# A change to a kernel

A Trainium2 kernel in raw Bass. Each change is traced through the code before it is run; then its result is given, and at the end why.

## The inputs

From the reference program:

~~~python
D_MODEL = 1024
BATCH = 1
SEQ = 512
DEPTH = 2
DEC_BATCH = 8
DEC_SEQ = 1
PAST_LEN = 2048
PAGE_SIZE = 128
N_A_LAYERS = DEPTH // 2
N_B_LAYERS = DEPTH - N_A_LAYERS
GROUP_CH = 16
N_GROUPS = D_MODEL // GROUP_CH
STATE_P = 64
DT_MIN = 0.001
DT_MAX = 0.1
N_HEADS = 16
HEAD_NOPE = 64
HEAD_ROPE = 32
HEAD_V = 64
KV_RANK = 256
Q_RANK = 384
ROPE_BASE = 10000.0
Q_BLOCK = 128
D_FF = 2816
FFN_RES = 0.5
EPS = 1e-6
NEG_BIG = -1e30
kernel_name = "yoco_s5_mla_macaron_step"
~~~

The reference program's inputs, by name, type and shape:

~~~text
x_prompt: float32 [1, 512, 1024]
x_sample: float32 [8, 1, 1024]
state_s5_re: float32 [1, 8, 64, 64]
state_s5_im: float32 [1, 8, 64, 64]
cache_ckv: float32 [160, 128, 256]
cache_kpe: float32 [160, 128, 32]
page_table: int32 [8, 16]
ffn_norm: float32 [2, 2, 1024]
ffn_w_gate: float32 [2, 2, 1024, 2816]
ffn_w_up: float32 [2, 2, 1024, 2816]
ffn_w_down: float32 [2, 2, 2816, 1024]
mix_norm: float32 [2, 1024]
s5_a_re: float32 [1, 64, 64]
s5_a_im: float32 [1, 64, 64]
s5_log_dt: float32 [1, 64]
s5_b_re: float32 [1, 64, 64, 16]
s5_b_im: float32 [1, 64, 64, 16]
s5_c_re: float32 [1, 64, 16, 64]
s5_c_im: float32 [1, 64, 16, 64]
s5_d: float32 [1, 1024]
s5_w_glu_v: float32 [1, 1024, 1024]
s5_w_glu_g: float32 [1, 1024, 1024]
mla_w_dq: float32 [1, 1024, 384]
mla_q_norm: float32 [1, 384]
mla_w_uq: float32 [1, 384, 16, 96]
mla_qn_norm: float32 [1, 64]
mla_qr_norm: float32 [1, 32]
mla_w_o: float32 [1, 1024, 1024]
kv_in_norm: float32 [1024]
kv_w_dkv: float32 [1024, 288]
kv_c_norm: float32 [256]
kv_kpe_norm: float32 [32]
kv_w_uk: float32 [256, 16, 64]
kv_w_uv: float32 [256, 16, 64]
~~~

## The kernel

This version passes the check below. Parts that the changes do not touch are left out, as marked.

~~~python
import math
from contextlib import ExitStack
import numpy as np
import concourse.bass as bass
from concourse import mybir
F32 = mybir.dt.float32
F32R = mybir.dt.float32r
I32 = mybir.dt.int32
BF16 = mybir.dt.bfloat16
ALU = mybir.AluOpType
ACT = mybir.ActivationFunctionType
AX = mybir.AxisListType
P = 128
D = 1024
KD = D // P
SEQ = 512
NB = 8
TOK = SEQ + NB
QTR = TOK // 4
HALF = TOK // 2
FF = 2816
NF = FF // P
HF = NF // 2
EPS = 1e-6
NG = 64
GC = 16
NS = 64
L = 8
NCH = SEQ // L
NBK = 8
SCAN_T = 4
QP = 4
NPAIR = NG // 2
NH = 16
DN = 64
DR = 32
DQ = DN + DR
DV = 64
R = 256
RT = R // P
QR = 384
QT = QR // P
PAST = 2048
PAGE = 128
NPG = PAST // PAGE
NPOOL = 160
SP_PG = 9
N_SP, N_POOL = 2 * SP_PG - 1, 2 * (NPG - SP_PG) + 1
AHEAD = 5
SCALE = float(DQ) ** -0.5
HP = 32
NQ = P // HP
KB = PAST // NQ
NEG = -1e30
G_FFN = [[0, 8], [16, 24]]
G_MIX = [32, 40]
G_KV, G_Q, G_C, G_D, G_QN, G_QR, G_KPE, G_ROWS = 48, 56, 59, 61, 69, 70, 71, 72
C_ID, C_MASK, C_ROT, C_BD = 0, 128, 256, 384
C_COS, C_SIN = 512, 512 + TOK
C_ST = C_SIN + TOK
C_PAR = C_ST + 64
C_IND = C_PAR + 2
C_INR = C_IND + HP + 2 * (NH // 2 - 1)
C_S32 = C_INR + HP + 4 * (NH // 4 - 1)
C_E4 = C_S32 + HP
C_COLS = C_E4 + NQ
C_GRP, C_ALL = C_COLS, C_COLS + D
S_STEPS = (3, 2, 1, 0)
T_STEPS = ((0, (0,)), (512, (1,)), (896, (2, 3)))
Q_POS = (0, 2, 1, 3)
NQT = 3 * NH // 4
Q_ORDER = [NH // 2 + g for g in range(NH // 4)] + list(range(NH // 2))
NSS = len(S_STEPS)
AFTER_CH = 2 * NPG * (R + DR) - (NQT + 2 * RT) * TOK
XQ = 48
INV2PI = 1.0 / (2.0 * math.pi)
MAGIC = 12582912.0
TWO_PI = (6.28125, 0.0019350051879882812, 3.01991598e-07)
PI_IN = 3.1415925
# ... lines 80 to 106 left out
    def __init__(self):
        self.nk = []
        self.dmas = []
        self.at = {}
    def add(self, name, nk, dmas=1):
        self.at.setdefault(name, len(self.nk))
        self.nk.append(nk)
        self.dmas.append(dmas)
    def arrived(self, n):
        return 16 * sum(self.dmas[m] for m in range(n % 2, n + 1, 2))
def plan():
    s = Slots()
    def ffn(name):
        for _ in range(2 * NF):
            s.add(name, KD)
        for _ in range(2 * KD):
            s.add(name + "d", HF)
# ... lines 124 to 142 left out
    def __init__(self, eng, sem):
        self.eng, self.sem, self.n = eng, sem, 0
    def __call__(self, ins):
        self.n = self.n + 1
        ins.then_inc(self.sem, 1)
        self.eng.wait_ge(self.sem, self.n)
def yoco_step(nc, inp, out):
# ... lines 150 to 153 left out
    with ctx:
        def take(scope, *tensors):
            return [scope.enter_context(nc.sbuf_tensor(*t)) for t in tensors]
        def sem(name):
            return ctx.enter_context(nc.semaphore(name))
# ... lines 159 to 163 left out
        x, sq, ta, tb, cst, gain, cT, kpT, ones, epsc, sd, rstd, rstc, rbc = take(
            ctx, ("x", [P, KD, TOK], F32), ("sq", [P, 2, TOK], F32), ("ta", [P, 2, TOK], F32),
            ("tb", [P, 2, TOK], F32), ("cst", [P, C_COLS], F32), ("gain", [P, G_ROWS], F32),
            ("cT", [P, RT, TOK], F32), ("kpT", [P, TOK], F32), ("ones", [P, P], F32), ("epsc", [P, 1], F32),
            ("sd", [P, 2 * QTR], F32), ("rstd", [P, QTR], F32), ("rstc", [P, 2 * QTR], F32), ("rbc", [P, TOK], F32))
# ... lines 169 to 219 left out
        ps = ctx.enter_context(nc.psum_tensor("ps", [P, 8, 512], F32))
        xsm = tb[:, 0, 0:2 * NPAIR * NB].rearrange("p (r n b) -> p r n b", r=2, n=NPAIR)
        nwt, wsel = (tb[:, i, 0:NB * HP].rearrange("p (b h) -> p b h", b=NB) for i in range(2))
        def prm(j, n=1):
            src, j = (cT[0:NG].rearrange("p r t -> p (r t)"), j) if j < 16 else (kpT[0:NG, :], j - 16)
            return src[:, j * NS:(j + n) * NS]
# ... lines 226 to 241 left out
        g_tr, g_rdy, x_tr, x_upd, sq_rdy, ss_done = (sem(n) for n in ("g_tr", "g_rdy", "x_tr", "x_upd", "sq_rdy", "ss_done"))
# ... lines 243 to 257 left out
            "down", "tile", "copied", "ss", "std", "rstd", "rb", "norm", "rot", "rdy"))
# ... lines 259 to 268 left out
        UPD = {"load": 0, "ffn00": 8, "glu": 16, "ffn01": 24, "ffn10": 32, "wo": 40, "ffn11": 48}
        SQ = {"load": 0, "ffn00": 8, "glu": 16, "ffn01": 24, "c": 32, "kp": 34, "ffn10": 35, "dq": 43, "wo": 46}
        HID = {"ffn00": 0, "ffn01": NF, "ffn10": 2 * NF, "ffn11": 3 * NF}
        NORM = {"ffn00": 1, "s5": 2, "ffn01": 3, "kv": 4, "ckv": 5, "mla": 6, "dq": 7, "ffn11": 8}
        GEN = {"ffn00": 0, "glu": 8, "ffn01": 16, "kv": 24, "ffn10": 32, "mla": 40, "ffn11": XQ + QT}
        GAIN = {"ffn00": G_FFN[0][0], "s5": G_MIX[0], "ffn01": G_FFN[0][1], "kv": G_KV, "ffn10": G_FFN[1][0],
                "mla": G_MIX[1], "ffn11": G_FFN[1][1]}
        NEXT = {"ffn01": "kv", "ffn10": "mla"}
        XN = {"glu": 0, "dq": KD}
        XF = {"glu": 0, "kv": KD - 1, "wo": 2 * (KD - 1)}
        LAYER = {"ffn00": (0, 0), "ffn01": (0, 1), "ffn10": (1, 0), "ffn11": (1, 1)}
        KV = at["kv"]
        DQ0, UQ0, PR0, WO0 = at["dq"], at["uq"], at["quad"], at["wo"]
        def halves(ap):
            return ap.rearrange("p (h t) -> p h t", h=2)
        def banks(b, rows=P):
            return ps[0:rows, b:b + 2, 0:HALF]
        def pieces(cuts, size=QTR):
            got = []
            for t in range(-(-TOK // size)):
                a, e = t * size, min(t * size + size, TOK)
                for n, (lo, hi) in enumerate(cuts):
                    if max(a, lo) < min(e, hi):
                        got.append((t, max(a, lo), min(e, hi), n, max(a, lo) - lo))
            return got
        HALVES, SPLIT = pieces([(0, HALF), (HALF, TOK)]), pieces([(0, SEQ), (SEQ, TOK)])
        def query_cols(par):
            def part(first, width, at_):
                def of_(buf, as_read=False):
                    rows = buf[par][:, 0:QT * 4 * DQ].rearrange("p (k m) -> p k m", k=QT)
                    if as_read:
                        return rows.rearrange("p k (h d) -> p k h d", d=DQ)[:, :, :, first:first + width]
                    return rows[:, :, at_:at_ + 4 * width].rearrange("p k (h d) -> p k h d", d=width)
                return of_
            def rotary(b):
                def of_(buf, as_read=False):
                    rows = buf[par][:, 0:QT * 4 * DQ].rearrange("p (k m) -> p k m", k=QT)
                    if as_read:
                        return rows.rearrange("p k (a b d) -> p k a b d", a=2, b=2)[:, :, :, b, DN:DQ]
                    return rows[:, :, 4 * DN + 2 * b * DR:4 * DN + 2 * (b + 1) * DR].rearrange("p k (a d) -> p k a d", a=2)
                return of_
# ... lines 310 to 313 left out
            def number(b):
                if b < NB:
                    numbers[b] = {g: eng.value_load(pt[0:1, b * NPG + g:b * NPG + g + 1], min_val=0, max_val=NPOOL - 1)
                                  for g in every}
# ... lines 318 to 338 left out
        def prob(i, h, t):
            w = P * (t + 1)
            if i % 2:
                at_ = (1152, 896, 512, 0)[t]
                return pp[:, h, at_:at_ + w]
            buf, at_ = ((sq, 256), (sq, 0), (tb, 0), (ta, 0))[t]
            return buf[:, h, at_:at_ + w]
        def chunk_scan(own, tt, tmp, lo, hi, done=None):
# ... lines 347 to 349 left out
            def advance(dst, src, k, w):
                both = [tmp[:, i, 0:2 * n * w].rearrange("p (r n b) -> p r n b", r=2, n=n) for i in range(2)]
                for i in range(2):
                    got = tt(both[i], mu[:, k, 2 * i:2 * i + 2, lo:hi].unsqueeze(3).to_broadcast([P, 2, n, w]),
                             src[:, i:i + 1, :, :].to_broadcast([P, 2, n, w]), ALU.mult)
                own(got)
                own(tt(both[0], both[0], both[1], ALU.add))
                return tt(dst, dst, both[0], ALU.add)
# ... lines 358 to 371 left out
            def load_x(j):
                sp.dma_start(xin[:, :, 256 * j:256 * j + 256],
                             inp["x_prompt"][0].rearrange("(t p) d -> p t d", p=P)[:, :, 256 * j:256 * j + 256]).then_inc(x_in[j], 16)
            def load(n, par, src, nk, width=P):
                if not (isinstance(n, int) and n < 2):
                    sp.wait_ge(w_lo, n - 1)
                sp.dma_start(raw[par][:, 0:nk * width].rearrange("p (k m) -> p k m", m=width), src).then_inc(w_in[par], 16)
            def ffn(name):
                b, (l, h) = at[name], LAYER[name]
                par = b % 2
                gate = inp["ffn_w_gate"][l, h].rearrange("(k p) f -> p k f", p=P)
                up = inp["ffn_w_up"][l, h].rearrange("(k p) f -> p k f", p=P)
                down = inp["ffn_w_down"][l, h].rearrange("(k p) f -> p k f", p=P)
                def stage1(f, n):
                    load(n, par, gate[:, :, bass.ds(f * P, P)], KD)
                    load(n + 1, 1 - par, up[:, :, bass.ds(f * P, P)], KD)
                if name == "ffn00":
                    load_x(0)
                    load_x(1)
                    load(0, 0, gate[:, :, 0:P], KD)
                    load_x(2)
                    load_x(3)
                    load(1, 1, up[:, :, 0:P], KD)
                else:
                    stage1(0, b)
                with sp.Fori(1, NF) as f:
                    stage1(f, f * 2 + b)
                with sp.Fori(0, KD) as d:
                    for half in range(2):
                        load(d * 2 + (b + 2 * NF + half), (b + half) % 2, down[:, half * HF:half * HF + HF, bass.ds(d * P, P)], HF)
# ... lines 402 to 438 left out
            def load_quad(q):
                n, par = PR0 + q, (PR0 + q) % 2
                sp.wait_ge(w_lo, n - 1)
                for o, src in ((0, ukd), (2 * RT, uvd)):
                    sp.dma_start(raw[par][:, o * P:(o + 2 * RT) * P].rearrange("p (t m) -> p t m", t=RT),
                                 src[:, :, 2 * q * P:2 * (q + 1) * P]).then_inc(w_in[par], 16)
# ... lines 445 to 447 left out
            def query_rows(i):
                for h in range(2):
                    sp.dma_start(qs[0:DN, 2 * (i % 2) + h, :], qq[DN * h:DN * h + DN, i, 0:SEQ]).then_inc(a_qs[i % 2], 16)
                    r0 = DN * h + DR * (i % 2)
                    sp.dma_start(qs[DN:DQ, 2 * (i % 2) + h, :], qq[r0:r0 + DR, NH // 2 + i // 2, 0:SEQ]).then_inc(a_qs[i % 2], 16)
# ... lines 453 to 486 left out
        def _(act):
# ... lines 488 to 497 left out
            def hi(n, par_, width=None):
                if isinstance(n, int) and n >= total:
                    return
                size = slots.nk[n] * P if width is None else width
                act.wait_ge(w_in[par_], slots.arrived(n))
                if n >= 2:
                    act.wait_ge(w_used, n - 1)
                run(wh[par_][:, 0:size], raw[par_][:, 0:size], ACT.Copy).then_inc(w_hi, 1)
            def his(n, width=None):
                hi(n, n % 2, width)
            def his_q(n):
                act.wait_ge(w_in[n % 2], slots.arrived(n))
                act.wait_ge(w_used, n - 1)
                for part in query_cols(n % 2):
                    last = run(part(wh), part(raw, True), ACT.Copy)
                last.then_inc(w_hi, 1)
            def hi_loop(n0, i, step, size):
                par_ = n0 % 2
                act.wait_ge(w_in[par_], i * (8 * step) + slots.arrived(n0))
                act.wait_ge(w_used, i * step + (n0 - 1))
                run(wh[par_][:, 0:size], raw[par_][:, 0:size], ACT.Copy).then_inc(w_hi, 1)
            def square(tick, par_, src, upd):
                act.wait_ge(upd[0], upd[1])
                if not (isinstance(tick, int) and tick < 2):
                    act.wait_ge(ss_done, tick - 1)
                run(sq[0:src.shape[0], par_, 0:TOK], src, ACT.Square).then_inc(sq_rdy, 1)
            def std(tick, width, n):
                act.wait_ge(ss_done, tick)
                run(sd[:, 0:QTR], ps[:, 4, 0:QTR], ACT.Sqrt, bias=epsc[:, 0:1], scale=1.0 / width).then_inc(std_rdy, 1)
            def high(name, k):
                g = GAIN[name]
                run(xh[:, k, :], x[:, k, :], ACT.Copy, scale=gain[:, g + k:g + k + 1]).then_inc(xh_rdy, 1)
            def high_freed(name, stage):
                for k in range(KD - 1):
                    act.wait_ge(x_free, XF[stage] + k + 1)
                    high(name, k)
# ... lines 534 to 543 left out
            def ffn(name):
# ... lines 545 to 555 left out
                def hidden(f, j, hi2, hi3, prev=None):
                    hi2()
                    if prev is not None:
                        prev()
                    act.wait_ge(f_g, f + (F + 1))
                    run(tb[:, j, :], ta[:, j, :], ACT.Sigmoid).then_inc(f_sig, 1)
                    hi3()
                    act.wait_ge(f_h, f + (F + 1))
                    run(hh[:, bass.ds(f, 1), :].rearrange("p a t -> p (a t)"), ta[:, j, :], ACT.Copy).then_inc(f_hi, 1)
                def hidden_at(f, prev=None):
                    hidden(f, f % 2, lambda: his(b + 2 * f + 2), lambda: his(b + 2 * f + 3), prev)
# ... lines 567 to 578 left out
                if S is None:
# ... lines 580 to 584 left out
                    return
                def updated(d, tick, par_, upd):
                    act.wait_ge(x_upd, upd)
                    if name in NEXT:
                        high(NEXT[name], d)
                    src = x[:, d, :] if isinstance(d, int) else x[:, bass.ds(d, 1), :].rearrange("p a t -> p (a t)")
                    square(tick, par_, src, (x_upd, upd))
# ... lines 592 to 604 left out
            def kv_std():
                act.wait_ge(ss_done, SQ["kp"] + 1)
                run(sd[:, 0:QTR], ps[:, 4, 0:QTR], ACT.Sqrt, bias=epsc[:, 0:1], scale=1.0 / R)
                run(sd[:, QTR:2 * QTR], ps[:, 5, 0:QTR], ACT.Sqrt, bias=epsc[:, 0:1], scale=1.0 / DR).then_inc(std_rdy, 1)
            def kv_out():
                act.wait_ge(k_op, 1)
                run(cko[:, :, 0:R], ps[:, 6:8, :].rearrange("p b (t r) -> p (b t) r", t=2), ACT.Copy)
                run(cko[:, :, R:R + DR], ps[:, 4, 0:4 * DR].rearrange("p (t r) -> p t r", t=4), ACT.Copy)
                run(cks[:, :], ps[0:NB, 5, 0:R + DR], ACT.Copy).then_inc(k_oe, 1)
# ... lines 614 to 617 left out
            def chunk_inputs(t):
                act.wait_ge(s_x, t + 1)
                x_ps = ps[:, 2 * (t % 2):2 * (t % 2) + 2, :]
                run(xs[:, :, QP * t:QP * t + QP, 1:NCH + 1], x_ps[:, :, 0:QP * NCH].rearrange("p r (q c) -> p r q c", q=QP), ACT.Copy)
                run(xsm[:, :, QP * t:QP * t + QP, :], x_ps[:, :, QP * NCH:QP * (NCH + NB)].rearrange("p r (q c) -> p r q c", q=QP), ACT.Copy).then_inc(s_xe, 1)
# ... lines 623 to 638 left out
            run(sq[:, 0, 0:4 * P], ps[:, 6, :], ACT.Copy)
            run(sq[0:2 * NPAIR, 1, 0:P], ps[0:2 * NPAIR, 7, 0:P], ACT.Copy).then_inc(s_fe, 1)
            act.wait_ge(s_fe, 1)
            for r in range(2):
                act.dma_start(out[2 + r][0, 0].rearrange("(n h) p -> n (h p)", h=2), sq[NPAIR * r:NPAIR * r + NPAIR, 1, 0:P]).then_inc(s_fo, 16)
                for j in range(2):
                    act.dma_start(out[4 + r][0].rearrange("b (n h) p -> n b (h p)", h=2)[16 * j:16 * j + 16], sq[:, 0, (2 * r + j) * P:(2 * r + j + 1) * P]).then_inc(s_fo, 16)
            def powers(t):
                act.wait_ge(s_e, KD + t + 1)
                if t >= 2:
                    act.wait_ge(s_cp, t - 1)
                    act.wait_ge(s_cpi, t - 1)
                run(lpz[:, t % 2, :, :], ps[:, 3:5, :], ACT.Copy).then_inc(s_z, 1)
# ... lines 652 to 668 left out
            for t in range(KD):
# ... lines 670 to 676 left out
                run(tb[:, t % 2, :], tb[:, t % 2, :], ACT.Sigmoid, scale=2.0 * math.sqrt(2.0 / math.pi)).then_inc(s_y4, 1)
                act.wait_ge(xn_rdy, XN["glu"] + t + 1)
                run(xh[:, t, :], sq[:, t % 2, 0:TOK], ACT.Copy).then_inc(xh_rdy, 1)
            act.dma_start(cst[:, C_COS:C_ST], inp["consts"][:, C_COS:C_ST]).then_inc(t_in, 16)
            his(g0 + 1)
            his(g0 + 2)
            for d in range(KD):
# ... lines 684 to 689 left out
                if d == KD - 1:
                    act.wait_ge(x_upd, UPD["glu"] + KD)
                    high("ffn01", d)
                square(SQ["glu"] + d, d % 2, x[:, d, :], (x_upd, UPD["glu"] + d + 1))
# ... lines 694 to 703 left out
            for k in range(RT + 1):
                act.wait_ge(k_ev, k + 1)
                run(kw[:, k, :], kpf[:, :] if k == RT else ckf[:, k, :], ACT.Square).then_inc(sq_rdy, 1)
            ffn("ffn10")
            his(DQ0 + 1)
# ... lines 709 to 720 left out
            for i in range(NQT):
# ... lines 722 to 731 left out
                if m == 2 and g + 2 < NH // 4:
                    his_q(UQ0 + g + 2)
                elif m == 2 and g + 2 == NH // 4:
                    his(PR0)
            act.wait_ge(q_ss, NQT)
# ... lines 737 to 750 left out
            def keys(i):
                act.wait_ge(a_k, i + 1)
                for h in range(2):
                    last = run(kk[0:DN, 2 * (i % 2) + h, :], ps[DN * h:DN * h + DN, 7, :], ACT.Copy)
                last.then_inc(a_ke, 1)
            def softmax(i, n):
                t = S_STEPS[n]
                act.wait_ge(a_m, i * NSS + n + 1)
                if i >= 2:
                    act.wait_ge(a_t, 6 * (i - 1))
                for h in range(2):
                    last = run(prob(i, h, t), ps[:, 2 * (n % 2) + h, 0:P * (t + 1)], ACT.Exp,
                               bias=nm[:, i % 2, t, h:h + 1], scale=SCALE, accum_out=sm[:, i % 2, t, h:h + 1])
                last.then_inc(a_e, 1)
            def probs(i, f):
                h, s = divmod(f, 3)
                c, blocks_ = T_STEPS[s]
                act.wait_ge(a_t, i * 6 + f + 1)
                if i >= 1:
                    act.wait_ge(a_o, i)
                w = sum(4 - b for b in blocks_) * P
                run(pT[:, h, c:c + w], ps[:, 4 + f % 2, 0:w], ACT.Copy).then_inc(a_te, 1)
            def weighted(i):
                act.wait_ge(a_o, i + 1)
                run(xh[:, i, 0:SEQ], ps[:, 6, :], ACT.Copy).then_inc(a_oh, 1)
# ... lines 776 to 780 left out
            def turned(b, q):
                act.wait_ge(d_t, b * 9 + q + 1)
                if b >= 1:
                    act.wait_ge(d_s, b)
                src = ps[:, (0, 1, 7)[(b * 9 + q) % 3], :]
                if q < 8:
                    run(cbT[:, q // 4, (q % 4) * 512:(q % 4) * 512 + 512], src, ACT.Copy).then_inc(d_ta, 1)
                else:
                    run(kbT[:, :, :], src.rearrange("p (g k) -> p g k", g=4), ACT.Copy).then_inc(d_ta, 1)
            for i in range(NH // 2):
                more = i + 1 < NH // 2
                if i % 2 == 0 and more:
                    his(PR0 + i // 2 + 2)
                if more:
# ... lines 795 to 831 left out
            for d in range(KD):
                if d < KD - 1:
                    his(WO0 + d + 2)
                else:
                    high_freed("ffn11", "wo")
                    act.wait_ge(x_upd, UPD["wo"] + KD)
                    high("ffn11", d)
                square(SQ["wo"] + d, (SQ["wo"] + d) % 2, x[:, d, :], (x_upd, UPD["wo"] + d + 1))
            ffn("ffn11")
        @block.vector
        def _(dve):
            own = Chain(dve, dch)
            V = nc.vector
            tt, stt, ts, copy = V.tensor_tensor, V.scalar_tensor_tensor, V.tensor_scalar, V.tensor_copy
            def lo(n, par_, width=None):
                if isinstance(n, int) and n >= total:
                    return
                size = slots.nk[n] * P if width is None else width
                dve.wait_ge(w_hi, n + 1)
                tt(wl[par_][:, 0:size], raw[par_][:, 0:size], wh[par_][:, 0:size], ALU.subtract).then_inc(w_lo, 1)
            def los(n, width=None):
                lo(n, n % 2, width)
            def los_q(n):
                dve.wait_ge(w_hi, n + 1)
                for part in query_cols(n % 2):
                    last = tt(part(wl), part(raw, True), part(wh), ALU.subtract)
                last.then_inc(w_lo, 1)
            def lo_loop(n0, i, step, size):
                par_ = n0 % 2
                dve.wait_ge(w_hi, i * step + (n0 + 1))
                tt(wl[par_][:, 0:size], raw[par_][:, 0:size], wh[par_][:, 0:size], ALU.subtract).then_inc(w_lo, 1)
            def rms(n, dst=rstd, cols=QTR):
                dve.wait_ge(std_rdy, n)
                V.reciprocal(dst[:, 0:cols], sd[:, 0:cols]).then_inc(rstd_rdy, 1)
            def rms_row(name):
                rms(NORM[name])
                dve.wait_ge(rb_rdy, NORM[name])
                own(copy(halves(rbc[:, :]), banks(6)))
            def low(name, k, at_):
                g = GAIN[name]
                dve.wait_ge(xh_rdy, at_ + 1)
                stt(xl[:, k, :], x[:, k, :], gain[:, g + k:g + k + 1], xh[:, k, :], ALU.mult, ALU.subtract).then_inc(xl_rdy, 1)
            dve.wait_ge(x_tr, 1)
            own(copy(x[:, :, SEQ:TOK], ps[:, 5, 0:KD * NB].rearrange("p (k b) -> p k b", b=NB)))
            for k in range(KD):
                dve.wait_ge(x_tr, k + 2)
                copy(x[:, k, 0:SEQ], ps[:, (2, 3, 6, 7)[k % 4], :]).then_inc(x_upd, 1)
                if k == 1:
                    dve.wait_ge(g_tr, 1)
                    copy(gain[:, 0:32], ps[:, 0, 0:32]).then_inc(g_rdy, 1)
                    dve.wait_ge(g_rdy, 1)
                if k >= 2:
                    dve.wait_ge(x_upd, k - 1)
# ... lines 885 to 911 left out
            def ffn(name):
                b, F, U = at[name], HID[name], UPD[name]
                bd = b + 2 * NF
                if name != "ffn00":
                    los(b + 1)
                if name in NORM:
                    rms_row(name)
                def hidden(f, j, lo2, lo3, mid=None, late=None):
# ... lines 920 to 922 left out
                    lo2()
                    if mid is not None:
                        mid()
                    dve.wait_ge(w_used, n + 2)
                    tt(halves(sq[:, j, :]), banks(2), halves(rbc[:, :]), ALU.mult).then_inc(f_u, 1)
                    dve.wait_ge(f_sig, f + (F + 1))
                    tt(ta[:, j, :], ta[:, j, :], tb[:, j, :], ALU.mult).then_inc(f_t, 1)
                    dve.wait_ge(f_t, f + (F + 1))
                    tt(ta[:, j, :], ta[:, j, :], sq[:, j, :], ALU.mult).then_inc(f_h, 1)
                    lo3()
                    dve.wait_ge(f_hi, f + (F + 1))
                    if name == "ffn10" and not isinstance(f, int):
                        dve.wait_ge(k_out, 64)
                    tt(hl[:, bass.ds(f, 1), :].rearrange("p a t -> p (a t)"), ta[:, j, :],
                       hh[:, bass.ds(f, 1), :].rearrange("p a t -> p (a t)"), ALU.subtract).then_inc(f_lo, 1)
                    if late is not None:
                        late()
                def hidden_at(f, mid=None, late=None):
                    hidden(f, f % 2, lambda: los(b + 2 * f + 2), lambda: los(b + 2 * f + 3), mid, late)
                i0 = 0
                if name == "ffn10":
                    i0 = 2
                    hidden_at(0, lambda: rms(NORM["ckv"], rstc, 2 * QTR), kv_norm)
                    hidden_at(1, kv_rope)
                    hidden_at(2)
                    hidden_at(3)
                with dve.Fori(i0, NF // 2 - 1) as i:
                    for j in range(2):
                        hidden(i * 2 + j, j, lambda: lo_loop(b + 2 * j + 2, i, 4, KD * P), lambda: lo_loop(b + 2 * j + 3, i, 4, KD * P))
                for f in (NF - 2, NF - 1):
                    hidden_at(f)
                def update(d, n, j):
                    xd = x[:, bass.ds(d, 1), :].rearrange("p a (h t) -> p (a h) t", h=2)
                    dve.wait_ge(w_used, n + 1)
                    stt(xd, banks(2 * j), 0.5, xd, ALU.mult, ALU.add).then_inc(x_upd, 1)
                def result(d, j):
                    if name != "ffn11":
                        return
                    dve.wait_ge(y_tr, d + 1)
                    copy(yo[:, :, bass.ds(d * P, P)], ps[:, 4 + 2 * j, :].rearrange("p (t m) -> p t m", t=4))
                    copy(yso[:, bass.ds(d * P, P)], ps[0:NB, 5 + 2 * j, 0:P]).then_inc(y_sb, 1)
                def updated(d, upd):
                    if name in NEXT:
                        dve.wait_ge(x_upd, upd)
                        low(NEXT[name], d, d + GEN[NEXT[name]])
                if name not in NEXT:
                    with dve.Fori(0, KD // 2 - 1) as i:
                        for j in range(2):
                            lo_loop(bd + 2 * j + 2, i, 4, HF * P)
                            update(i * 2 + j, i * 4 + (bd + 2 * j + 1), j)
                            lo_loop(bd + 2 * j + 3, i, 4, HF * P)
                            result(i * 2 + j, j)
                for d in range(0 if name in NEXT else KD - 2, KD):
                    los(bd + 2 * d + 2)
                    update(d, bd + 2 * d + 1, d % 2)
                    if d < KD - 1:
                        los(bd + 2 * d + 3)
                    updated(d, U + d + 1)
                    result(d, d % 2)
            def kv_norm():
                dve.wait_ge(rb_rdy, NORM["ckv"])
                for k in range(RT):
                    stt(halves(cT[:, k, :]), halves(ckf[:, k, :]), gain[:, G_C + k:G_C + k + 1], banks(6), ALU.mult, ALU.mult)
                stt(halves(kw[:, 0, :]), halves(kpf[:, :]), gain[:, G_KPE:G_KPE + 1], banks(4), ALU.mult, ALU.mult).then_inc(k_n, 1)
            def kv_rope():
                dve.wait_ge(k_n, 1)
                dve.wait_ge(t_in, 16)
                tt(kw[:, 1, :], kw[:, 0, :], cosT, ALU.mult)
                dve.wait_ge(k_rot, 1)
                own(tt(halves(kw[:, 2, :]), halves(sinT), banks(4), ALU.mult))
                tt(kpT[:, :], kw[:, 1, :], kw[:, 2, :], ALU.add).then_inc(k_rdy, 1)
            ffn("ffn00")
            rms(NORM["s5"])
            dve.wait_ge(rb_rdy, NORM["s5"])
            for k in range(KD):
                g_ = gain[:, GAIN["s5"] + k:GAIN["s5"] + k + 1]
# ... lines 999 to 1008 left out
            def blocks(t):
                if t >= 2:
                    dve.wait_ge(s_x, t - 1)
                for q in range(QP):
                    rows = slice(32 * q, 32 * q + 32)
                    copy(ue[rows, t % 2, :, q, :], u[rows, t, 0:SEQ].rearrange("p (i c) -> p i c", i=L))
                    last = copy(use[rows, t % 2, q, :], u[rows, t, SEQ:TOK])
                last.then_inc(s_ue, 1)
# ... lines 1017 to 1025 left out
                def f_(r):
                    return fz[:, t % 2, r * NS:r * NS + NS].unsqueeze(1).to_broadcast([P, 2, NS])
# ... lines 1028 to 1049 left out
            def kernel_taps(t):
                dve.wait_ge(s_kp, t + 1)
                tt(kt[:, :, :], ps[:, 5:7, :].rearrange("p b (k m) -> p (b k) m", k=4),
                   cst[:, C_BD:C_BD + P].unsqueeze(1).to_broadcast([P, L, P]), ALU.mult).then_inc(s_k, 1)
            def powers_im(t):
                dve.wait_ge(s_z, KD + t + 1)
                if t >= 1:
                    dve.wait_ge(s_cpi, t)
                if t >= 2:
                    dve.wait_ge(s_ctp, t - 1)
                cpw, lre, lim, tmp = (a.rearrange("p (j s) -> p j s", s=NS) for a in (
                    cp[:, t % 2, 1], lpz[:, t % 2, 0], lpz[:, t % 2, 1], cpd[:, :]))
                tt(cpw, lre, cz[:, 1, t:t + 1, :].to_broadcast([P, L, NS]), ALU.mult)
                own(tt(tmp, lim, cz[:, 0, t:t + 1, :].to_broadcast([P, L, NS]), ALU.mult))
                tt(cpw, cpw, tmp, ALU.add).then_inc(s_cpi, 1)
# ... lines 1065 to 1067 left out
            for t in range(KD):
# ... lines 1069 to 1072 left out
                stt(ta[:, j, SEQ:TOK], u[:, t, SEQ:TOK], g_, ps[:, 2, NB * t:NB * t + NB], ALU.mult, ALU.add).then_inc(s_y1, 1)
                if t + 2 < KD:
                    powers_im(t + 2)
                if t + 1 < KD:
                    kernel_taps(t + 1)
                dve.wait_ge(s_y2, t + 1)
                own(ts(tb[:, j, :], tb[:, j, :], 0.044715, 1.0, ALU.mult, ALU.add))
                tt(tb[:, j, :], tb[:, j, :], ta[:, j, :], ALU.mult).then_inc(s_y3, 1)
                dve.wait_ge(s_y4, t + 1)
                if t < 2:
                    dve.wait_ge(s_fo, 96)
                tt(sq[:, j, 0:SEQ].rearrange("p (c i) -> p i c", i=L), ta[:, j, 0:SEQ].rearrange("p (i c) -> p i c", i=L),
                   tb[:, j, 0:SEQ].rearrange("p (i c) -> p i c", i=L), ALU.mult)
                tt(sq[:, j, SEQ:TOK], ta[:, j, SEQ:TOK], tb[:, j, SEQ:TOK], ALU.mult).then_inc(xn_rdy, 1)
                dve.wait_ge(xh_rdy, GEN["glu"] + t + 1)
                tt(xl[:, t, :], sq[:, j, 0:TOK], xh[:, t, :], ALU.subtract).then_inc(xl_rdy, 1)
            g0 = at["glu"]
            los(g0 + 1)
            los(g0 + 2)
            for d in range(KD):
                j = d % 2
                if d < KD - 1:
                    los(g0 + 2 * d + 3)
                else:
                    dve.wait_ge(x_upd, UPD["glu"] + d)
                    for k in range(KD - 1):
                        low("ffn01", k, GEN["ffn01"] + k)
                dve.wait_ge(g_sig, d + 1)
                own(tt(halves(tb[:, j, :]), halves(tb[:, j, :]), banks(2 * j), ALU.mult))
                tt(x[:, d, :], x[:, d, :], tb[:, j, :], ALU.add).then_inc(x_upd, 1)
                if d < KD - 1:
                    los(g0 + 2 * d + 4)
            dve.wait_ge(x_upd, UPD["glu"] + KD)
            low("ffn01", KD - 1, GEN["ffn01"] + KD - 1)
            ffn("ffn01")
            los(KV + 1)
            rms_row("kv")
            los(KV + 2)
            for k in range(RT):
                dve.wait_ge(w_used, KV + k + 1)
                tt(halves(ckf[:, k, :]), banks(2 * k), halves(rbc[:, :]), ALU.mult).then_inc(k_ev, 1)
            los(KV + 3)
            for k in range(KD):
                low("ffn10", k, GEN["ffn10"] + k)
            dve.wait_ge(w_used, KV + 3)
            tt(halves(kpf[:, :]), banks(4), halves(rbc[:, :]), ALU.mult).then_inc(k_ev, 1)
            ffn("ffn10")
            los(DQ0 + 1)
            rms_row("mla")
# ... lines 1122 to 1131 left out
            def split_q(k):
                dve.wait_ge(xh_rdy, XQ + k + 1)
                tt(cql[:, k, :], ta[:, k % 2, :], cqh[:, k, :], ALU.subtract).then_inc(xl_rdy, 1)
# ... lines 1135 to 1152 left out
            def rope(n):
                tile = Q_ORDER[n]
                dve.wait_ge(q_n, n + 1)
                if n >= 1:
                    dve.wait_ge(q_rdy, n)
                tt(ta[:, 0, :], qq[:, tile, :], cosT, ALU.mult)
                dve.wait_ge(q_rot, n + 1)
                own(tt(halves(tb[:, 0, :]), halves(sinT), banks(2 * (n % 2)), ALU.mult))
                tt(qq[:, tile, :], ta[:, 0, :], tb[:, 0, :], ALU.add).then_inc(q_rdy, 1)
# ... lines 1162 to 1173 left out
            def values(q, part):
                if part:
                    dve.wait_ge(w_used, PR0 + q + 1)
                else:
                    dve.wait_ge(a_v, q + 1)
                if q >= 2:
                    dve.wait_ge(a_o, 2 * q - 2)
                copy(vv[:, q % 2, 2 * part:2 * part + 2, :], ps[:, 7, :].rearrange("p (t m) -> p t m", t=2)).then_inc(a_ve, 1)
            def maximum(i, n):
                t = S_STEPS[n]
                step = i * NSS + n
                dve.wait_ge(a_s, step + 1)
                if step >= 1:
                    dve.wait_ge(a_m, step)
                own(V.tensor_reduce(mx[:, i % 2, t, :], ps[:, 2 * (n % 2):2 * (n % 2) + 2, 0:P * (t + 1)], AX.X, ALU.max))
                ts(nm[:, i % 2, t, :], mx[:, i % 2, t, :], -SCALE, None, ALU.mult).then_inc(a_m, 1)
            def normalise(i, n):
                t = S_STEPS[n]
                dve.wait_ge(a_e, i * NSS + n + 1)
                own(V.reciprocal(rs[:, i % 2, t, :], sm[:, i % 2, t, :]))
                for h in range(2):
                    p_ = prob(i, h, t)
                    last = ts(p_, p_, rs[:, i % 2, t, h:h + 1], None, ALU.mult)
                last.then_inc(a_p, 1)
            def probs(i, f):
                h, s = divmod(f, 3)
                c, blocks_ = T_STEPS[s]
                dve.wait_ge(a_t, i * 6 + f + 1)
                if i >= 1:
                    dve.wait_ge(a_o, i)
                w = sum(4 - b for b in blocks_) * P
                copy(pT[:, h, c:c + w], ps[:, 4 + f % 2, 0:w]).then_inc(a_to, 1)
            def weighted(i):
                dve.wait_ge(a_oh, i + 1)
                tt(xl[:, i, 0:SEQ], ps[:, 6, :], xh[:, i, 0:SEQ], ALU.subtract).then_inc(a_ol, 1)
# ... lines 1209 to 1216 left out
            def turned(b, q):
                dve.wait_ge(d_t, b * 9 + q + 1)
                if b >= 1:
                    dve.wait_ge(d_s, b)
                copy(cbT[:, q // 4, (q % 4) * 512:(q % 4) * 512 + 512], ps[:, (0, 1, 7)[(b * 9 + q) % 3], :]).then_inc(d_td, 1)
# ... lines 1222 to 1316 left out
        def _(pe):
            mm = nc.tensor.matmul
            def product(n, par_, nk, srcs, bank, width=P, ready=None, first=True, last=True, free=False, each=None):
                h_, l_, k0 = srcs
                pe.wait_ge(w_lo, n + 1)
                for k in range(nk):
                    if ready is not None:
                        pe.wait_ge(ready[0], ready[1] + k + 1)
                    for m, (w, srcs_) in enumerate(((wh, (h_, l_)), (wl, (h_,)))):
                        for half in range(2):
                            for s, src in enumerate(srcs_):
                                got = mm(ps[0:width, bank + half, 0:HALF], w[par_][:, k * width:k * width + width],
                                         src[:, k0 + k, half * HALF:half * HALF + HALF],
                                         start=first and k == 0 and m == 0 and s == 0, stop=last and k == nk - 1 and m == 1)
                    if free and k < nk - 1:
                        got.then_inc(x_free, 1)
                    if each is not None and k < nk - 1:
                        each(k)
                got.then_inc(w_used, 1)
            X = (xh, xl, 0)
            def turn(dst, src, rows=P):
                return nc.tensor.transpose(dst, src, ident[0:rows, 0:rows])
            def sums(tick, par_, first, bank=4, rows=P, src=sq):
                pe.wait_ge(sq_rdy, tick + 1)
                for j in range(NQ):
                    got = mm(ps[HP * j:HP * j + HP, bank, 0:QTR], ones[0:rows, 0:HP], src[0:rows, par_, j * QTR:j * QTR + QTR],
                             start=first, stop=True, skip_group_check=True)
                got.then_inc(ss_done, 1)
            def spread(cuts, bank, src, off=0):
                for j, a, e, n, c in cuts:
                    got = mm(ps[:, bank + n, c:c + e - a], cst[:, C_E4 + j:C_E4 + j + 1].to_broadcast([P, P]),
                             src[:, off + a - j * QTR:off + e - j * QTR], start=True, stop=True, skip_group_check=True)
                return got
            def spread_rms(name, cuts):
                pe.wait_ge(rstd_rdy, NORM[name])
                spread(cuts, 6, rstd).then_inc(rb_rdy, 1)
# ... lines 1353 to 1368 left out
            def ffn(name):
                b, F, U, S, G = at[name], HID[name], UPD[name], SQ.get(name), GEN[name]
                bd = b + 2 * NF
                def hidden(f, n):
                    pe.wait_ge(f_g, f + F)
                    product(n, b % 2, KD, X, 0)
                    pe.wait_ge(f_u, f + F)
                    product(n + 1, 1 - b % 2, KD, X, 2)
# ... lines 1377 to 1389 left out
                else:
                    last = {"ffn00": SQ["load"], "ffn01": SQ["glu"], "ffn11": SQ["wo"]}[name] + KD - 1
                    if name == "ffn00":
                        def each(k):
                            sums(last - KD + 1 + k, k % 2, k == 0)
                        product(b, b % 2, KD, X, 0, ready=(xl_rdy, G), each=each)
                    else:
                        pe.wait_ge(x_upd, {"ffn01": UPD["glu"], "ffn11": UPD["wo"]}[name] + KD - 1)
                        product(b, b % 2, KD, X, 0, ready=(xl_rdy, G))
                    sums(last, last % 2, False)
                    product(b + 1, 1 - b % 2, KD, X, 2)
                    if name == "ffn00":
# ... lines 1402 to 1406 left out
                with pe.Fori(1, NF // 2) as i:
                    for j in range(2):
                        hidden(i * 2 + j, i * 4 + (b + 2 * j))
                def down(d, n, j, prev=None):
                    if isinstance(d, int) and d == 0:
                        pe.wait_ge(f_lo, F + HF)
                        pe.wait_ge(f_g, F + NF)
                    if isinstance(d, int) and d == 1:
                        pe.wait_ge(f_u, F + NF)
                    if not (isinstance(d, int) and d < 2):
                        pe.wait_ge(x_upd, d + (U - 1))
                    product(n, bd % 2, HF, (hh, hl, 0), 2 * j, last=False)
                    if isinstance(d, int) and d == 0:
                        pe.wait_ge(f_lo, F + NF)
                    if prev is not None:
                        prev()
                    product(n + 1, 1 - bd % 2, HF, (hh, hl, HF), 2 * j, first=False)
                def result(d):
                    pe.wait_ge(x_upd, U + d + 1)
                    if d >= 2:
                        pe.wait_ge(y_sb, d - 1)
                    for t in range(4):
                        turn(ps[:, 4 + 2 * (d % 2), t * P:t * P + P], x[:, d, t * P:t * P + P])
                    turn(ps[0:NB, 5 + 2 * (d % 2), 0:P], x[:, d, SEQ:TOK]).then_inc(y_tr, 1)
                if name == "ffn11":
                    for d in range(KD):
                        down(d, bd + 2 * d, d % 2, (lambda: result(d - 1)) if d else None)
                    result(KD - 1)
                    return
                down(0, bd, 0)
                down(1, bd + 2, 1, lambda: sums(S, S % 2, True))
                with pe.Fori(1, KD // 2) as i:
                    for j in range(2):
                        down(i * 2 + j, i * 4 + (bd + 2 * j), j, lambda: sums(i * 2 + (S + j - 1), (S + j - 1) % 2, False))
                if name == "ffn00":
                    sums(S + KD - 1, (S + KD - 1) % 2, False)
            def kv_sums():
                pe.wait_ge(k_ev, RT + 1)
                for k in range(RT):
                    sums(SQ["c"] + k, k, k == 0, src=kw)
                sums(SQ["kp"], RT, True, 5, DR, src=kw)
            def kv_spread():
                pe.wait_ge(rstd_rdy, NORM["ckv"])
                spread(HALVES, 6, rstc)
                spread(HALVES, 4, rstc, QTR).then_inc(rb_rdy, 1)
            def kv_rotate():
                pe.wait_ge(k_n, 1)
                for half in range(2):
                    got = mm(ps[:, 4 + half, 0:HALF], cst[:, C_ROT:C_ROT + P], kw[:, 0, half * HALF:half * HALF + HALF], start=True, stop=True)
                got.then_inc(k_rot, 1)
            def kv_turn():
                for t in range(4):
                    for r in range(RT):
                        turn(ps[:, 6 + t // 2, (t % 2) * R + r * P:(t % 2) * R + r * P + P], cT[:, r, t * P:t * P + P])
                pe.wait_ge(k_rdy, 1)
                for r in range(RT):
                    turn(ps[0:NB, 5, r * P:r * P + P], cT[:, r, SEQ:TOK])
                for t in range(4):
                    turn(ps[:, 4, t * DR:t * DR + DR], kpT[0:DR, t * P:t * P + P], DR)
                turn(ps[0:NB, 5, R:R + DR], kpT[0:DR, SEQ:TOK], DR).then_inc(k_op, 1)
# ... lines 1467 to 1472 left out
            def group_rows(t):
                return cst[0:NG, C_COS + P * t:C_COS + P * t + P]
# ... lines 1475 to 1518 left out
            def powers_out(t):
                if t == 0:
                    pe.wait_ge(s_xe, KD)
                for r in range(2):
                    got = mm(ps[:, 3 + r, :], group_rows(t), lpw[:, r, :, :].rearrange("p j s -> p (j s)"), start=True, stop=True)
                got.then_inc(s_e, 1)
# ... lines 1525 to 1542 left out
            def taps(t):
                pe.wait_ge(s_ct, t + 1)
                for b in range(2):
                    for r in range(2):
                        got = mm(ps[:, 5 + b, :], bt[:, t % 2, r, :], ct[:, t % 2, 4 * b:4 * b + 4, r, :], start=r == 0, stop=r == 1)
                got.then_inc(s_kp, 1)
# ... lines 1549 to 1553 left out
            for t in range(KD):
                if t >= 2:
                    pe.wait_ge(s_y1, t - 1)
                for i in range(L):
                    for r in range(2):
                        for q in range(QP):
                            mm(ps[32 * q:32 * q + 32, t % 2, i * NCH:i * NCH + NCH], ct[:, t % 2, i + 1, r, 32 * q:32 * q + 32],
                               xs[:, r, QP * t + q, 0:NCH], start=i == 0 and r == 0, stop=False, skip_group_check=True)
                if t + 1 < KD:
                    turn_out(t + 1)
                pe.wait_ge(s_k, t + 1)
                for j in range(L):
                    mm(ps[:, t % 2, j * NCH:SEQ], kt[:, j, :], u[:, t, 0:(L - j) * NCH], start=False, stop=j == L - 1, skip_group_check=True)
                if t >= 1:
                    pe.wait_ge(s_y1, t)
                for q in range(QP):
                    for r in range(2):
                        got = mm(ps[32 * q:32 * q + 32, 2, NB * t:NB * t + NB], ct[:, t % 2, 0, r, 32 * q:32 * q + 32],
                                 sn[:, r, QP * t + q, :], start=r == 0, stop=r == 1, skip_group_check=True)
                got.then_inc(s_yp, 1)
                if t + 2 < KD:
                    pe.wait_ge(s_ct, t + 2)
                    powers_out(t + 2)
                if t + 1 < KD:
                    taps(t + 1)
            g0, U, S = at["glu"], UPD["glu"], SQ["glu"]
            pe.wait_ge(s_y1, KD)
            for d in range(KD):
                if d >= 2:
                    pe.wait_ge(x_upd, U + d - 1)
                product(g0 + 2 * d, g0 % 2, KD, X, 2 * (d % 2), ready=(xl_rdy, GEN["glu"]) if d == 0 else None)
                if d >= 1:
                    sums(S + d - 1, (S + d - 1) % 2, d == 1)
                    pe.wait_ge(g_sig, d)
                product(g0 + 2 * d + 1, 1 - g0 % 2, KD, X, 5, free=d == KD - 1)
            ffn("ffn01")
            pe.wait_ge(x_upd, UPD["ffn01"] + KD - 1)
            product(KV, KV % 2, KD, X, 0, ready=(xl_rdy, GEN["kv"]))
            sums(SQ["ffn01"] + KD - 1, (SQ["ffn01"] + KD - 1) % 2, False)
            product(KV + 1, (KV + 1) % 2, KD, X, 2)
            spread_rms("kv", HALVES)
            product(KV + 2, (KV + 2) % 2, KD, X, 4, free=True)
            ffn("ffn10")
            pe.wait_ge(x_upd, UPD["ffn10"] + KD - 1)
            product(DQ0, DQ0 % 2, KD, X, 0, ready=(xl_rdy, GEN["mla"]))
            sums(SQ["ffn10"] + KD - 1, (SQ["ffn10"] + KD - 1) % 2, False)
            product(DQ0 + 1, (DQ0 + 1) % 2, KD, X, 2)
            spread_rms("mla", HALVES)
            product(DQ0 + 2, (DQ0 + 2) % 2, KD, X, 4)
            for k in range(QT):
                sums(SQ["dq"] + k, (SQ["dq"] + k) % 2, k == 0)
            spread_rms("dq", HALVES)
            def query(i):
                g, m = divmod(i, 3)
# ... lines 1608 to 1612 left out
                for k in range(QT):
                    if i == 0:
                        pe.wait_ge(xl_rdy, XQ + k + 1)
                    for o, (w, srcs) in enumerate(((wh, (cqh, cql)), (wl, (cqh,)))):
                        cols = w[n % 2][:, k * 4 * DQ + m * P:k * 4 * DQ + m * P + P]
                        for half in range(2):
                            for s, src in enumerate(srcs):
                                got = mm(ps[:, 2 * (i % 2) + half, 0:HALF], cols, src[:, k, half * HALF:half * HALF + HALF],
                                         start=k == 0 and o == 0 and s == 0, stop=k == QT - 1 and o == 1)
                got.then_inc(w_used if m == 2 else q_p, 1)
            def mean_squares(i):
                g, m = divmod(i, 3)
                at_ = C_INR + 4 * (NH // 4 - 1 - g) if m == 2 else C_IND + 2 * (NH // 2 - 1 - 2 * g - m)
                pe.wait_ge(q_ev, i + 1)
                for t in range(NQ):
                    got = mm(ps[HP * t:HP * t + HP, 4, 0:QTR], cst[:, at_:at_ + HP], qsq[:, i % 2, t * QTR:t * QTR + QTR],
                             start=i == 0, stop=i == NQT - 1, skip_group_check=True)
                got.then_inc(q_ss, 1)
# ... lines 1631 to 1643 left out
            def rotated(n):
                pe.wait_ge(q_n, n + 1)
                if n >= 2:
                    pe.wait_ge(q_rdy, n - 1)
                for half in range(2):
                    got = mm(ps[:, 2 * (n % 2) + half, 0:HALF], cst[:, C_ROT:C_ROT + P], qq[:, Q_ORDER[n], half * HALF:half * HALF + HALF],
                             start=True, stop=True)
                got.then_inc(q_rot, 1)
# ... lines 1652 to 1675 left out
            for r in range(RT):
                mm(ps[0:NB, 3, 0:NB * HP], cT[:, r, SEQ:TOK], qlat[:, r, :, :].rearrange("p b h -> p (b h)"), start=r == 0, stop=False)
            got = mm(ps[0:NB, 3, 0:NB * HP], kpT[0:DR, SEQ:TOK], qpe[0:DR, :, 0, :], start=False, stop=True)
            got.then_inc(l_s, 1)
            terms = ((wh, chh), (wh, chl), (wl, chh))
            def keys(i):
# ... lines 1682 to 1689 left out
                for r in range(RT):
                    for m, (w, c) in enumerate(terms):
                        at_ = 2 * r * P + (i % 2) * P
                        got = mm(ps[:, 7, :], w[par_][:, at_:at_ + P], c[:, r, 0:SEQ], start=r == 0 and m == 0, stop=r == RT - 1 and m == 2)
                got.then_inc(a_k, 1)
            def values(q, part):
                par_ = (PR0 + q) % 2
                pe.wait_ge(a_ke, 2 * q + 1 + (part if q else 1))
                if q == 0 and part == 1:
                    pe.wait_ge(a_ve, 1)
                for t in range(2):
                    rows = slice((2 * part + t) * P, (2 * part + t + 1) * P)
                    for r in range(RT):
                        for m, (w, c) in enumerate(terms):
                            at_ = (RT + r) * 2 * P
                            got = mm(ps[:, 7, t * 2 * P:(t + 1) * 2 * P], c[:, r, rows], w[par_][:, at_:at_ + 2 * P],
                                     start=r == 0 and m == 0, stop=r == RT - 1 and m == 2, skip_group_check=True)
                    if part == 1 and t == 1:
                        got.then_inc(w_used, 1)
                    elif t == 1:
# ... lines 1710 to 1729 left out
            def turned_probs(i, f):
# ... lines 1731 to 1734 left out
                if before >= 0:
                    pe.wait_ge(a_to if f % 2 else a_te, before // 2 + 1)
                c = 0
                for kb_ in T_STEPS[s][1]:
# ... lines 1739 to 1875 left out
        def _(pool):
            own = Chain(pool, gch)
            G = nc.gpsimd
# ... lines 1879 to 1896 left out
            T = G.tensor_tensor
# ... lines 1898 to 1985 left out
INS = ["x_prompt", "x_sample", "state_s5_re", "state_s5_im", "cache_ckv", "cache_kpe", "page_table",
# ... lines 1987 to 1990 left out
OUTS = [(1, SEQ, D), (NB, 1, D), (1, 1, NG, NS), (1, 1, NG, NS), (1, NB, NG, NS), (1, NB, NG, NS),
        (1, SEQ, R), (1, SEQ, DR), (NB, 1, R), (NB, 1, DR)]
def kernel(**inputs):
    import concourse.bacc as bacc
    from concourse.bass_utils import run_bass_kernel_spmd
    nc = bacc.Bacc("TRN2", target_bir_lowering=False, num_devices=1)
    arrays = {name: np.ascontiguousarray(inputs[name]) for name in INS}
    arrays["consts"] = constants()
    inp = {name: nc.dram_tensor(name, a.shape, mybir.dt.from_np(a.dtype), kind="ExternalInput").ap()
           for name, a in arrays.items()}
    out = [nc.dram_tensor(f"out_{i}", shape, F32, kind="ExternalOutput").ap() for i, shape in enumerate(OUTS)]
    yoco_step(nc, inp, out)
    r = run_bass_kernel_spmd(nc, [arrays], core_ids=[0])
    return tuple(r.results[0][f"out_{i}"] for i in range(len(OUTS)))
~~~

## The check

Each version is built for the chip and then run in the instruction-level simulator with its race detector on. The run must end, and the outputs must be finite and agree with the reference within bounds. A version can fail by a data race, a semaphore race, a deadlock, NaN or inf, wrong values, a read of memory that it has not written, or a refusal by the build. The simulator fills memory that was never written with NaN and refuses most reads of bytes that still belong to an earlier tile. The race detector takes semaphore waits and drains, with what follows from them, as order. Queue order serves between TensorE's matmuls and transposes, except in the row-tile case below; on another engine it does not order a compute instruction's write after an earlier compute instruction's read, whatever the distance. It also counts as data races, when nothing orders them, two engines on one PSUM bank and 32-partition quadrant, reads included; two matmuls from different row tiles of one tiling mode into one bank and quadrant; and two Pool instructions in which different Q7 cores both read or both write the same 16 partitions, the cores being counted from each operand's start partition. A wait on an engine's compute instruction covers its earlier compute instructions. Most reads of SBUF or PSUM bytes last written under another tensor's name are refused, padding included.

## Change 1, to the kernel above

~~~diff
--- before.py
+++ after.py
@@ -860,6 +860,10 @@
                 par_ = n0 % 2
                 dve.wait_ge(w_hi, i * step + (n0 + 1))
                 tt(wl[par_][:, 0:size], raw[par_][:, 0:size], wh[par_][:, 0:size], ALU.subtract).then_inc(w_lo, 1)
+            def add_squares(tick):
+                now, before = tick % 2, (tick - 1) % 2
+                dve.wait_ge(sq_rdy, tick + 1)
+                tt(sq[:, now, :], sq[:, now, :], sq[:, before, :], ALU.add).then_inc(ss_done, 1)
             def rms(n, dst=rstd, cols=QTR):
                 dve.wait_ge(std_rdy, n)
                 V.reciprocal(dst[:, 0:cols], sd[:, 0:cols]).then_inc(rstd_rdy, 1)
@@ -974,6 +978,10 @@
                             result(i * 2 + j, j)
                 for d in range(0 if name in NEXT else KD - 2, KD):
                     los(bd + 2 * d + 2)
+                    if name in NEXT and d >= 2:
+                        if d >= 3:
+                            dve.wait_ge(ss_done, SQ[name] + d - 2)
+                        add_squares(SQ[name] + d - 1)
                     update(d, bd + 2 * d + 1, d % 2)
                     if d < KD - 1:
                         los(bd + 2 * d + 3)
@@ -1097,6 +1105,10 @@
                     dve.wait_ge(x_upd, UPD["glu"] + d)
                     for k in range(KD - 1):
                         low("ffn01", k, GEN["ffn01"] + k)
+                if d >= 2:
+                    if d >= 3:
+                        dve.wait_ge(ss_done, SQ["glu"] + d - 2)
+                    add_squares(SQ["glu"] + d - 1)
                 dve.wait_ge(g_sig, d + 1)
                 own(tt(halves(tb[:, j, :]), halves(tb[:, j, :]), banks(2 * j), ALU.mult))
                 tt(x[:, d, :], x[:, d, :], tb[:, j, :], ALU.add).then_inc(x_upd, 1)
@@ -1434,10 +1446,15 @@
                     result(KD - 1)
                     return
                 down(0, bd, 0)
-                down(1, bd + 2, 1, lambda: sums(S, S % 2, True))
+                each = name not in NEXT
+                down(1, bd + 2, 1, (lambda: sums(S, S % 2, True)) if each else None)
                 with pe.Fori(1, KD // 2) as i:
                     for j in range(2):
-                        down(i * 2 + j, i * 4 + (bd + 2 * j), j, lambda: sums(i * 2 + (S + j - 1), (S + j - 1) % 2, False))
+                        down(i * 2 + j, i * 4 + (bd + 2 * j), j,
+                             (lambda: sums(i * 2 + (S + j - 1), (S + j - 1) % 2, False)) if each else None)
+                if not each:
+                    pe.wait_ge(ss_done, S + KD - 2)
+                    sums(S + KD - 2, S % 2, True)
                 if name == "ffn00":
                     sums(S + KD - 1, (S + KD - 1) % 2, False)
             def kv_sums():
@@ -1582,8 +1599,10 @@
                 if d >= 2:
                     pe.wait_ge(x_upd, U + d - 1)
                 product(g0 + 2 * d, g0 % 2, KD, X, 2 * (d % 2), ready=(xl_rdy, GEN["glu"]) if d == 0 else None)
+                if d == KD - 1:
+                    pe.wait_ge(ss_done, S + KD - 2)
+                    sums(S + KD - 2, S % 2, True)
                 if d >= 1:
-                    sums(S + d - 1, (S + d - 1) % 2, d == 1)
                     pe.wait_ge(g_sig, d)
                 product(g0 + 2 * d + 1, 1 - g0 % 2, KD, X, 5, free=d == KD - 1)
             ffn("ffn01")
~~~

### Trace

1. The hunks in order.
- Hunk 1: new DVE helper `add_squares(tick)`. It waits on `sq_rdy`, adds `sq[:, before, :]` into `sq[:, now, :]` and increments `ss_done`.
- Hunk 2: DVE `ffn` tail for names in `NEXT` (ffn01, ffn10), d = 2..7. It waits on `ss_done` and calls `add_squares(SQ[name] + d - 1)`.
- Hunk 3: the same in the DVE glu loop with `SQ["glu"]` = 16.
- Hunk 4: PE `ffn`. For ffn01 and ffn10 the seven per-d `sums` go. One `sums(S + KD - 2, S % 2, True)` into bank 4 follows the loop, behind a wait on `ss_done`.
- Hunk 5: PE glu loop. The seven per-d `sums` go, and one `sums` is issued at d = 7.

2. Operand legality. `add_squares` is a `tensor_tensor` on fp32 SBUF. Both inputs start at partition 0, the shape is [128, 520], and it runs in place on `now`. All bytes are under the name `sq` and are written by `square` first. The instruction is legal and takes no new space.

3. Increments of `ss_done` for a stage with base S.
- Before the change, PE incremented once per tick, so the value was t + 1 after tick t.
- Now DVE increments for ticks S+1..S+6, which is six increments. PE's `sums(S+6, ..., True)` adds one and the later `sums(S+7, ..., False)` adds one.
- The total is 8, so the value at the end of the stage is S+8, as before.
- From S, `add_squares(S+k)` leaves the value at S+k. The PE sum leaves S+7 and the last sum leaves S+8.
- `std` takes its tick from a call that is left out. Tick S+8 would still be met by the final sum.

4. The meaning of ACT's wait has shifted. `square(tick)` has `act.wait_ge(ss_done, tick - 1)` and then overwrites `sq[:, tick % 2]`. Take glu, S = 16:
- `square(16)` waits for 15 and `square(17)` waits for 16. Both are met by the previous stage.
- `square(18)` writes slot 0 and waits for 17. That value is `add_squares(17)` complete, the last reader of slot 0, so the write is ordered.
- `square(19)` writes slot 1 and waits for 18. That is `add_squares(18)`, which read slot 1 as `before`.
- `square(22)` waits for 21, which is `add_squares(21)`.
- `square(23)` writes slot 1 and waits for 22, which is `add_squares(22)`, the last reader of slot 1.
Every overwrite follows the read of the running sum that it destroys.

5. DVE against itself. `add_squares(18)` at d = 3 reads slot 1, which `add_squares(17)` wrote. The Trainium skill, VectorE: DVE Perf Modes, warns that a same-engine read-after-write needs a semaphore. The line `dve.wait_ge(ss_done, SQ["glu"] + d - 2)` waits for 17 at d = 3, which is exactly that completion. At d = 7 it waits for 21 before `add_squares(22)`. At d = 2 the call reads `square(16)` and `square(17)`, and `sq_rdy >= 18` covers both. The write to `now` comes after `square` of the same tick, which itself waited on the earlier reader.

6. Values.
- Slot 1 after tick 17 holds s16+s17. Slot 0 after tick 18 holds s16..s18. After tick 22, slot 22 % 2 = 0 holds s16..s22.
- `sums(22, S % 2, True)` reads slot 0, since (S+6) % 2 = S % 2.
- For ffn10, S = 35: tick 41 is slot 1 and 35 % 2 = 1. The ffn01 calls of `updated` that give `par_` are left out. The old PE lines used `(S + j - 1) % 2`, which is tick % 2.
- `start=True` clears the bits of bank 4 per quadrant. Each of the four matmuls writes its own quadrant `HP * j`. The last `sums(S+7, ..., False)` accumulates on top.
- Between the two sums, PE writes banks 5 and 6 (`product(..., 5)`) and banks 0 and 1, not bank 4.
The sum of squares is unchanged apart from rounding order.

7. PE's read of slot S % 2. It follows `pe.wait_ge(ss_done, S + KD - 2)`, which is `add_squares(S+6)` complete. Who next writes that slot?
- After glu the next writer is DVE `hidden` of ffn01, `sq[:, 0]`. It sits behind `w_used >= n + 2`, a later PE product, and behind `rms_row`, so the earlier `sums` is covered.
- After ffn01 (S = 24), ticks 32 to 34 write `kw`, not `sq`. The ffn10 `hidden` again waits on later PE products.
- After ffn10, `square(43)` writes slot 1 and waits for 42, which is the PE sum of tick 41. `square(44)` waits for 43, the sum of tick 42.
All three are closed.

8. Could a wait on `ss_done` be met by different increments, now that two engines increment it?
- `add_squares(S+1)` must come after the value reached S. In ffn10, value 35 is reached by `kv_sums`. DVE had waited on `std_rdy` in `rms(NORM["ckv"], ...)`, and `kv_std` waited for `ss_done >= 35`.
- In ffn01, `rms_row("ffn01")` follows the `std` after tick 23. In glu, `rms(NORM["s5"])` follows the ffn00 sums.
- DVE increments are chained by the waits of step 5. PE's increment to S+7 waits for S+6, and PE's next increment follows on its own queue.
The increments form one chain, and each wait has a single increment that meets it.

9. Waits that leave with the removed `sums`: `sq_rdy >= tick + 1` at each d, which implied `x_upd >= U + d` at trip d.
- `down(d)` overwrites banks 2*(d % 2) behind its own `x_upd >= d + (U - 1)`. The removed wait stood after the first product, and the second product uses the same banks, so nothing is lost.
- In glu, the product into banks 2*(d % 2) keeps `x_upd >= U + d - 1`. Banks 5 and 6 keep `g_sig >= d`. The sigmoid lines that increment `g_sig` are left out.
- The first write to bank 4 now comes later than it did before. In glu, `powers`, one of the earlier readers, is covered by `pe.wait_ge(s_y1, KD)` and by the waits that follow it.
- The ordering of PE's KV product after DVE `low` rests on `ready=(xl_rdy, ...)`, which is untouched.

10. Deadlock in glu.
- DVE at trip d needs `square(16+d-1)`. That needs `x_upd` of trip d-1 and `add_squares(16+d-2)`, both earlier on DVE.
- On ACT, `square(16+d-1)` stands in iteration d-1. Up to that square, iteration d-1 needs the PE products 2(d-1) and 2d-1, whose `los` DVE issued earlier.
- At d = 7, PE waits for 22 after `product(g0+14)`. DVE at d = 7 first runs `low("ffn01", k)` for k < 7, which waits on `xh_rdy`. ACT gives that through `high_freed`, which waits on `x_free`.
- `x_free` is incremented only in `product(g0 + 2 * d + 1, ..., free=d == KD - 1)`, the product at d = 7 that now stands after `pe.wait_ge(ss_done, S + KD - 2)`.

11. Following that suspicion through.
- The DVE order at d = 7 is `wait x_upd`, then seven `low("ffn01", k, 16 + k)`, then `add_squares(22)`.
- `low` waits for `xh_rdy >= 17`. The glu copies bring `xh_rdy` to 16.
- Value 17 needs `high("ffn01", 0)`, which overwrites `xh[:, 0]`, an input of `product(g0+15)`.
- The ACT call sits in the left-out lines 684 to 689. `XF["glu"] = 0`, the `free=` flag and the printed wo loop (`high_freed("ffn11", "wo")`) show that these writes are gated by `x_free`. The printed glu lines issue only `high("ffn01", 7)`.
- The cycle is: PE waits for `ss_done >= 22`; that needs `add_squares(22)`; that stands behind `low("ffn01", 0)`; that needs `high("ffn01", 0)`; that needs `x_free >= 1`; that needs `product(g0+15)`, which stands behind PE's wait.
- No other increment can lift `ss_done` from 21. The old `sums(22)` needed only `square(22)` from ACT iteration 6.

12. The ffn01 and ffn10 tails have no such cycle. PE's wait comes after all `down` products, and `add_squares(S+6)` needs `updated(6)` and nothing that stands behind that wait.

13. Weighing. Legality, values, `sq` hazards and the semaphore chain all close. The cycle of step 11 holds on every schedule at glu d = 7, and no earlier fault was found. One link, the call of `high_freed` for glu, is left out, but `XF`, `free=` and the overwrite of `xh` require it. The forecast is a deadlock.

Verdict before the run: it deadlocks (chance of passing: 4 in 100).

### Result

The version deadlocked.

~~~text
DeadlockException: Deadlock detected!
simulate(): machine quiescent with 21 timeline(s) still parked — deadlock:
  core 0 I-15751: parked on SemWait { wait: SyncWait { sync_type: semaphore, id: 186, ant_name: Some("kv_out_sb"), wait_mode: sem_ge_imm, wait_value: Some(1), wait_reg: None }, receive_overhead_ns: 8 }
  core 0 I-161: parked on SemWait { wait: SyncWait { sync_type: semaphore, id: 103, ant_name: Some("w_lo"), wait_mode: sem_ge_reg, wait_value: None, wait_reg: Some("SP_tmp_158") }, receive_overhead_ns: 0 }
  core 0 I-2310: parked on SemWait { wait: SyncWait { sync_type: semaphore, id: 117, ant_name: Some("x_free"), wait_mode: sem_ge_imm, wait_value: Some(1), wait_reg: None }, receive_overhead_ns: 8 }
  core 0 I-4378: parked on SemWait { wait: SyncWait { sync_type: semaphore, id: 128, ant_name: Some("xh_rdy"), wait_mode: sem_ge_imm, wait_value: Some(17), wait_reg: None }, receive_overhead_ns: 7 }
[cut]
~~~

## Trying a fix

Step 11 found this fault. `x_free` 1 is the wait in `high_freed`, likely ACT's left-out glu call; `xh_rdy` 17 is DVE's `low("ffn01", 0)`. PE's `ss_done` line is cut. PE must issue the last glu product before waiting for 22.

~~~diff
--- before.py
+++ after.py
@@ -1600,10 +1600,9 @@
                     pe.wait_ge(x_upd, U + d - 1)
                 product(g0 + 2 * d, g0 % 2, KD, X, 2 * (d % 2), ready=(xl_rdy, GEN["glu"]) if d == 0 else None)
-                if d == KD - 1:
-                    pe.wait_ge(ss_done, S + KD - 2)
-                    sums(S + KD - 2, S % 2, True)
                 if d >= 1:
                     pe.wait_ge(g_sig, d)
                 product(g0 + 2 * d + 1, 1 - g0 % 2, KD, X, 5, free=d == KD - 1)
+            pe.wait_ge(ss_done, S + KD - 2)
+            sums(S + KD - 2, S % 2, True)
             ffn("ffn01")
             pe.wait_ge(x_upd, UPD["ffn01"] + KD - 1)
~~~

The last glu product now raises `x_free` to 7 without `ss_done` 22, so the highs, the lows and `add_squares(22)` can run, and the sum follows. It still precedes `sums(23)`, uses bank 4 away from banks 5 and 6, and reads slot 0 before ffn01's `hidden` may overwrite it. Counts stay the same. The remaining risk is a race or wait in left-out lines, above all in the ffn01 and ffn10 tails that the deadlock kept from running. Chance of passing: 84 in 100.

The patched version passed the check.

The pass confirms that the cycle is gone in the simulator; the patched version was not run on a chip. The patch cures the fault and keeps the single summed matmul group. It moves that wait and that sum behind the last glu product on TensorE's queue. The try's "PE must issue the last glu product before waiting for 22" is too strong: VectorE could instead call `add_squares(22)` before its `low` calls. The try guessed at the left-out glu call of `high_freed`.

## Why change 1 failed

The rule comes from the code: a wait never passes if its only increment depends on an instruction issued behind that wait on the same engine.

The `low` calls stood ahead on VectorE in the original kernel too. What protected the lines there was that the sum of tick 22 waited only on `sq_rdy` >= 23, which ScalarE's trip 6 supplies.

A chip would hang too (not run): the Trainium skill, Debugging Trainium Hangs, lists unsatisfiable semaphore waits as a cause of hangs.

The trace in hindsight. Step 11 decided it, with the right cycle and values.

Step 10 has one false word: "`x_free` is incremented only in" the glu product. `product(KV + 2, ..., free=True)` increments it too, but later on TensorE's queue, so the cycle stands.

Step 11 inferred the left-out glu call of `high_freed`; the message's wait on `x_free` agrees with it. Step 3 (`std` tick), step 6 (`par_`), step 7 (`square(43)`, `square(44)`), step 8 (the `std` calls), step 9 (`g_sig`) and step 12 (ScalarE's calls of `updated`) rested on left-out lines. The patched version keeps those lines, and its pass settles them for the simulator only. The trace named no second fault, and the run showed none.

To carry over. When a change makes one engine wait on an increment that another engine now issues, list every wait ahead of that increment on the issuing engine, on the loop's special last trip too. Follow each one back to see whether it needs an instruction that stands after the new wait.
